# A change to a kernel

A Trainium2 kernel in raw Bass. Each change is traced through the code before it is run; then its result is given, and at the end why.

## The inputs

From the reference program:

~~~python
D_MODEL = 1024
BATCH = 1
SEQ = 512
DEPTH = 2
DEC_BATCH = 8
DEC_SEQ = 16
PAST_LEN = 256
CHUNK = 64
WINDOW = 128
WINDOW_CHUNKS = WINDOW // CHUNK
H_A = 8
KV_A = 2
G_A = H_A // KV_A
HD_A = 64
H_B = 8
Q_LORA = 384
KV_LORA = 256
NOPE_B = 64
ROPE_B = 32
HALF_B = ROPE_B // 2
V_B = 64
ROPE_THETA = 10000.0
N_BUCKETS = 32
MAX_DISTANCE = 128
D_FF = int(math.ceil(8 * D_MODEL / 3 / 256)) * 256
EPS = 1e-6
QBLOCK = 128
NEG = -1e30
SPLITS = [H_A * HD_A, KV_A * HD_A, KV_A * HD_A, Q_LORA, KV_LORA, ROPE_B, D_MODEL, D_MODEL]
D_IN = sum(SPLITS)
SPLIT_IDX = [int(i) for i in np.cumsum(SPLITS)[:-1]]
kernel_name = 'hybrid_swa_sink_mla_streaming_step'
_drawn_inputs = setup_inputs
def setup_inputs(seed: int = 0) -> dict:
    key = jax.random.key(seed)
    ks = jax.random.split(key, 24)
    def nrm(i, shape, scale):
        return jax.random.normal(ks[i], shape, jnp.float32) * scale
    wrows = min(WINDOW, PAST_LEN)
    return {
        'x_prompt': nrm(0, (BATCH, SEQ, D_MODEL), 1.0),
        'x_sample': nrm(1, (DEC_BATCH, DEC_SEQ, D_MODEL), 1.0),
        'cache_a_k': nrm(2, (DEPTH, DEC_BATCH, wrows, KV_A, HD_A), 1.0),
        'cache_a_v': nrm(3, (DEPTH, DEC_BATCH, wrows, KV_A, HD_A), 1.0),
        'cache_b_ckv': nrm(4, (DEPTH, DEC_BATCH, PAST_LEN, KV_LORA), 1.0),
        'cache_b_kpe': nrm(5, (DEPTH, DEC_BATCH, PAST_LEN, ROPE_B), 1.0),
        'rel_table': nrm(6, (N_BUCKETS, H_A), 0.5),
        'g_mix': 1.0 + nrm(7, (DEPTH, D_MODEL), 0.01),
        'w_in': nrm(8, (DEPTH, D_MODEL, D_IN), D_MODEL ** -0.5),
        'sink_a': nrm(9, (DEPTH, H_A), 0.5),
        'g_cq': 1.0 + nrm(10, (DEPTH, Q_LORA), 0.01),
        'w_uq': nrm(11, (DEPTH, Q_LORA, H_B * (NOPE_B + ROPE_B)), Q_LORA ** -0.5),
        'g_ckv': 1.0 + nrm(12, (DEPTH, KV_LORA), 0.01),
        'w_ukv': nrm(13, (DEPTH, KV_LORA, H_B * (NOPE_B + V_B)), KV_LORA ** -0.5),
        'w_oa': nrm(14, (DEPTH, H_A * HD_A, D_MODEL), (H_A * HD_A) ** -0.5),
        'w_ob': nrm(15, (DEPTH, H_B * V_B, D_MODEL), (H_B * V_B) ** -0.5),
        'w_out': nrm(16, (DEPTH, D_MODEL, D_MODEL), D_MODEL ** -0.5),
        'g_ffn': 1.0 + nrm(17, (DEPTH, D_MODEL), 0.01),
        'w_gate': nrm(18, (DEPTH, D_MODEL, D_FF), D_MODEL ** -0.5),
        'w_up': nrm(19, (DEPTH, D_MODEL, D_FF), D_MODEL ** -0.5),
        'w_down': nrm(20, (DEPTH, D_FF, D_MODEL), D_FF ** -0.5),
        'g_final': 1.0 + nrm(21, (D_MODEL,), 0.01),
    }
def setup_inputs(seed=0):
    import zlib
    import numpy as np
    out = dict(_drawn_inputs(seed))
    spreads = {}
    factors = {'g_mix': 5.52,
     'sink_a': 64.0,
     'g_cq': 8.0,
     'g_ckv': 5.74,
     'g_ffn': 5.419,
     'g_final': 30.078}
    for name, (base, spread) in spreads.items():
        noise = np.random.default_rng([zlib.crc32(name.encode()), seed]).standard_normal(out[name].shape)
        drawn = base * np.exp(spread * noise) if base else spread * noise
        out[name] = __import__('jax').numpy.asarray(drawn.astype(out[name].dtype))
    for name, factor in factors.items():
        out[name] = (out[name] * factor).astype(out[name].dtype)
    return out
~~~

## The kernel

This version passes the check below. Parts that the changes do not touch are left out, as marked.

~~~python
import math
from contextlib import ExitStack
import numpy as np
import concourse.bass as bass
from concourse import mybir
F32 = mybir.dt.float32
F32R = mybir.dt.float32r
ALU = mybir.AluOpType
ACT = mybir.ActivationFunctionType
AX = mybir.AxisListType
P = 128
D_MODEL, DEPTH = 1024, 2
SEQ, DEC_BATCH, DEC_SEQ, PAST = 512, 8, 16, 256
CHUNK, WINDOW = 64, 128
KV_A, G_A, HD_A = 2, 4, 64
H_B, NOPE, ROPE, V_B = 8, 64, 32, 64
Q_LORA, KV_LORA = 384, 256
D_FF = 2816
# ... lines 19 to 22 left out
HALF = T // 2
KD = D_MODEL // P
KQ, KC = Q_LORA // P, KV_LORA // P
N_CHUNK = SEQ // CHUNK
N_QT = SEQ // P
QK_B = NOPE + ROPE
SCALE_A, SCALE_B = HD_A**-0.5, QK_B**-0.5
SEEN = PAST - (PAST // CHUNK - 1) * CHUNK
KEYS_A = SEEN + DEC_SEQ
KEYS_B = PAST + DEC_SEQ
REL = 192
FF_PASSES = [5, 4, 4, 4, 5]
FF_LEAD = 4
PAIRS = D_FF // P - FF_LEAD
KH = KD // 2
A11, S2, A12, S3, S1, A22, S4 = range(7)
N_IN = 12
GATES = 2 * KD
GATES_A = 1 + N_CHUNK // 2 + DEC_BATCH // 4
# ... lines 42 to 45 left out
UNIT_MERGE = UNIT_GB + GATES - GATES_A + 1
# ... lines 47 to 50 left out
TILE_UQ = N_IN
# ... lines 52 to 59 left out
TILES = TILE_DOWN + KD * len(FF_PASSES)
# ... lines 61 to 66 left out
CREDIT = 2
J_A, J_SA, J_B, J_SB = 0, N_CHUNK, N_CHUNK + DEC_BATCH, N_CHUNK + DEC_BATCH + N_QT * H_B
JOBS = J_SB + DEC_BATCH
O_SA, O_B = N_CHUNK, N_CHUNK + DEC_BATCH
O_SB = O_B + N_QT
# ... lines 72 to 81 stand in the diff
        return GATE_B + 5, j - J_B - 2 * H_B, 1
    if j >= J_SB:
        return GATES - 2, j - J_SB, 1
# ... lines 85 to 90 left out
    return part[0] if part and part[1] + part[2] == KD else None
def gate_unit(g, block=0):
    if g < GATES_A:
# ... lines 94 to 100 stand in the diff
def nhi_count(l, k, n):
    return l * 4 * KH + 2 * LOW_ORDER.index((k, 2 * ((n - 1) // 2))) + (n - 1) % 2 + 1
def pass_pairs(p):
# ... lines 104 to 168 left out
def build(nc, io):
    with ExitStack() as ctx:
# ... lines 171 to 179 left out
        def sem(name):
            return ctx.enter_context(nc.semaphore(name))
# ... lines 182 to 214 left out
        vwin = at("vwin", [P, N_CHUNK, P], F32, B0 + 24 * T)
# ... lines 216 to 226 left out
        va_c = at("va_c", [KEYS_A, DEC_BATCH, P], F32, D0 + 2048)
# ... lines 228 to 238 left out
        pT = at("pT", [P, 2, 512], F32, H0 + 4096)
# ... lines 240 to 297 left out
        acc = ctx.enter_context(nc.psum_tensor("acc", [P, 2, 2, 512], F32))
        psS = ctx.enter_context(nc.psum_tensor("psS", [P, 2, 512], F32))
        psU = ctx.enter_context(nc.psum_tensor("psU", [P, 2, 512], F32))
        psT, psO = psU[:, 0, :], psU[:, 1, :]
        bank = [psS[:, 0, :], psS[:, 1, :], psT, psO]
# ... lines 303 to 314 left out
        acc_full, s_evac = sem("acc_full"), sem("evacuated")
# ... lines 316 to 330 left out
        s_scored, s_maxed, s_exped, s_probs = sem("scored"), sem("maxed"), sem("exped"), sem("probs_ready")
        s_turned, s_pT, s_pv, s_o = sem("probs_turned"), sem("pT_copied"), sem("pv_done"), sem("o_copied")
# ... lines 333 to 350 left out
        s_p1, s_u2, s_u3, s_c22, s_last_two = sem("p1_copied"), sem("u2_ready"), sem("u3_ready"), sem("c22_ready"), sem("c21_c12_ready")
        s_silu_a, s_silu_b, s_times, s_ahi = sem("silu_first"), sem("silu_second"), sem("act_times"), sem("act_hi_ready")
        dve_chain = sem("dve_chain")
# ... lines 354 to 360 stand in the diff
            return acc[:, m % 2, :, 0:HALF]
        def rows_of(t, k, n):
            return t[k % 2][:, 2 * n:2 * n + 2, :]
# ... lines 364 to 369 left out
        def wait_alone(engine, sem_, value):
            engine.wait_ge(sem_, value)
            engine.sem_inc(waits_counted, 1)
        block = ctx.enter_context(nc.Block())
        @block.sync
        def _(sp):
# ... lines 376 to 404 left out
            sp.dma_start(io["rel_rows"].rearrange("h (q r) -> h q r", r=REL),
                         rel_row[:, :].unsqueeze(1).to_broadcast([8, CHUNK, REL])).then_inc(rel_stored, 16)
            load(AHEAD_RAW, AHEAD_RAW % 2)
            sp.wait_ge(rel_stored, 16)
            for h in range(8):
                bands = io["rel_rows"][h, CHUNK - 1:CHUNK - 1 + CHUNK * (REL - 1)].rearrange("(q r) -> q r", r=REL - 1)
                hh = h % 2
                sp.dma_start(bias_p[hh * CHUNK:(hh + 1) * CHUNK, h // 2, :], bands[:, 0:WINDOW]).then_inc(bias_loaded, 16)
                sp.dma_start(bias_s[h * DEC_SEQ:(h + 1) * DEC_SEQ, :], bands[0:DEC_SEQ, 0:KEYS_A]).then_inc(bias_loaded, 16)
            for l in range(DEPTH):
                for n in range(AHEAD_RAW + (1 if l == 0 else 0), AHEAD_RAW + 4):
                    load(l * UNITS + n, n % 2)
                sp.wait_ge(s_evac, l * TILES + (CREDIT + 1))
                sp.dma_start(ka_c[:, :, :], io["ka_c"][l]).then_inc(acache_loaded, 16)
                sp.dma_start(va_c[0:SEEN, :, :], io["va_c"][l]).then_inc(acache_loaded, 16)
# ... lines 420 to 423 left out
                def store_gate(g):
                    sp.wait_ge(s_sig, l * GATES + (g + 1))
                    sp.dma_start(io["gates"][l * GATES + g], gate[:, g % 2, :]).then_inc(gates_stored[g % 2], 16)
                for n in range(N_IN + 2, UNIT_UQ + 3):
# ... lines 428 to 430 left out
                    if n == N_IN + 6:
                        wait_alone(sp, s_kpe, l + 1)
                        sp.wait_ge(s_evac, l * TILES + (CREDIT + N_IN))
# ... lines 434 to 454 left out
                sp.wait_ge(s_evac, l * TILES + (CREDIT + TILE_MERGE))
# ... lines 456 to 460 left out
                for b in range(DEC_BATCH):
                    s = b % 4
                    if b >= 4:
                        sp.wait_ge(s_scored, l * JOBS + (J_SB + b - 3))
                    sp.dma_start(cb_t[:, s, :, 0:PAST], io["cb_t"][l * DEC_BATCH + b]).then_inc(bcache_loaded[s], 16)
                    sp.dma_start(cb_p[0:ROPE, s, 0:PAST], io["cb_p"][l * DEC_BATCH + b]).then_inc(bcache_loaded[s], 16)
                    if b == 0 or b >= 4:
                        sp.wait_ge(s_pv, l * JOBS + (J_SB + b - 3 if b else J_SB))
# ... lines 469 to 477 left out
                def gates_back(c):
# ... lines 479 to 482 left out
                    for q in range(2):
                        sp.wait_ge(gates_stored[q], l * (8 * GATES) + 16 * (c + 1))
                        sp.dma_start(tmp[2 * (c % 2) + q][:, :], io["gates"][l * GATES + (2 * c + q)]).then_inc(gates_in[c % 2], 16)
# ... lines 486 to 525 left out
        def _(pool):
# ... lines 527 to 544 left out
            def sums(l, i):
# ... lines 546 to 548 left out
                src = raw[raw_of(i)]
# ... lines 550 to 576 left out
        def _(act):
            sqr, sqt = Signal(s_sq, 5 + 2 * KD, KD), Signal(s_sqrt, 4)
            def high(l, k, i=None, each=0, cols=KD * P, tiles_done=None):
                slot, pair = k % 2, k // 2
                loaded = l * (16 * UNITS // 2) + 16 * (pair + 1)
                used = l * UNITS + k
                if i is not None:
                    loaded, used = loaded + i * (8 * each), used + i * each
                act.wait_ge(w_loaded[slot], loaded)
                if tiles_done is None:
                    act.wait_ge(w_started, used)
                else:
                    act.wait_ge(acc_full, l * TILES + tiles_done)
                act.activation(w_hi[:, slot, 0:cols], w_raw[:, slot, 0:cols], ACT.Copy).then_inc(s_w_hi, 1)
# ... lines 591 to 636 left out
            def lead_root(l):
# ... lines 638 to 642 left out
                act.activation(two(rstd[:, :]), psS[:, :, 0:HALF], ACT.Copy).then_inc(s_lead_copied, 1)
                high(l, UNIT_FF + 2)
            def lead_silu(l, t):
                act.wait_ge(s_evac, l * TILES + (CREDIT + TILE_FF + 2 * t + 1))
                act.activation(half_p1[0][:, :], half_p1[0][:, :], ACT.Silu).then_inc(s_silu, 1)
            def lead_high(l, t):
                act.wait_ge(s_evac, l * TILES + (CREDIT + TILE_FF + 2 * t + 2))
# ... lines 650 to 741 left out
            def exps(l, j, parts, width, src, with_sink):
                act.wait_ge(s_maxed, l * JOBS + (j + 1))
                s = j % 2
                for i in range(parts):
                    last = act.activation(width(probs, s, i), src(i), ACT.Exp, bias=nm[:, s, i:i + 1],
# ... lines 747 to 750 left out
            def turn(l, j, pieces):
                act.wait_ge(s_turned, l * JOBS + (j + 1))
                for rows, cols in pieces:
                    last = act.activation(pT[0:rows, j % 2, cols], psT[0:rows, cols], ACT.Copy)
                last.then_inc(s_pT, 1)
            def out_copy(l, j, dst, src):
                act.wait_ge(s_pv, l * JOBS + (j + 1))
                act.activation(dst, src, ACT.Copy).then_inc(s_o, 1)
            def exp_a(l, j):
                if j < J_SA:
                    lo = CHUNK if j == 0 else 0
                    part = lambda t, s, i: free3(t[:, s, :])[:, i, lo:]
                    exps(l, j, 4, part, lambda i: part(probs, j % 2, i), True)
                else:
                    part = lambda t, s, i: t[:, s, 0:KEYS_A]
                    exps(l, j, 1, part, lambda i: probs[:, j % 2, 0:KEYS_A], True)
            def turn_a(l, j):
                rows = CHUNK if j == 0 else P
                turn(l, j, [(rows, slice(0, 512))] if j < J_SA else [(KEYS_A, slice(0, P))])
            def out_a(l, j):
# ... lines 771 to 781 stand in the diff
                exps(l, j, 1, lambda t, s, i: t[:, s, 0:nk], lambda i: score_bank(j)[:, 0:nk], False)
            def turn_b(l, j):
                if j < J_SB:
                    turn(l, j, [(P, slice(0, ((j - J_B) // H_B + 1) * P))])
                else:
                    turn(l, j, [(P, slice(0, PAST)), (DEC_SEQ, slice(PAST, PAST + P))])
            def out_b(l, j):
                if j < J_SB:
                    t, h = divmod(j - J_B, H_B)
                    if h == H_B - 1:
                        out_copy(l, j, obT[:, :, t * P:(t + 1) * P], free3(psO))
                else:
                    b = j - J_SB
                    out_copy(l, j, o_lat[:, :, :, b * DEC_SEQ:(b + 1) * DEC_SEQ],
                             psO[:, 0:KC * P].rearrange("p (a h q) -> p a h q", a=KC, q=DEC_SEQ))
# ... lines 797 to 802 stand in the diff
                    if j + 1 < last:
                        exp(l, j + 1)
                    if j == first and lead == GATE_B:
                        high(l, gate_unit(lead) + 1)
                    turn(l, j)
                    if j == first:
                        sigmoid(l, lead)
                    else:
                        out(l, j - 1)
                        if gate_ended(j - 1) is not None:
                            sigmoid(l, gate_ended(j - 1))
                    if gate_started(j) is not None:
                        high(l, gate_unit(gate_started(j)) + 1)
                out(l, last - 1)
                if gate_ended(last - 1) is not None:
                    sigmoid(l, gate_ended(last - 1))
            for l in range(DEPTH):
                sqr.layer(l)
                sqt.layer(l)
                for m in range(N_IN):
                    if m == 0:
                        act.wait_ge(acc_full, l * TILES + 1)
                        high(l, AHEAD_HI)
                        for j in range(2):
                            act.wait_ge(acc_full, l * TILES + (j + 1))
                            act.activation(two(cq_raw[:, j, :]), acc2(j), ACT.Copy).then_inc(s_evac, 1)
                        root(l, 0, psS, rstd, D_MODEL, 1 + AHEAD_HI)
                    elif m == 1:
                        act.wait_ge(s_cq_scaled, l * 2 + 1)
                        sqr.fire(act.activation(sum_c[:, :], cq_raw[:, 0, :], ACT.Square))
                    elif m in (2, 3):
                        if m == 2:
                            act.wait_ge(s_cq_scaled, l * 2 + 2)
                        else:
                            act.wait_ge(s_evac, l * TILES + (CREDIT + m))
                        sqr.fire(act.activation(sq[:, (m - 1) % 2, :], cq_raw[:, m - 1, :], ACT.Square))
                    elif m == 4:
                        act.wait_ge(stat_done, l * 4 + 2)
                    if m in (4, 5):
                        act.wait_ge(s_evac, l * TILES + (CREDIT + m))
# ... lines 843 to 845 left out
                    if 1 < m < N_IN - 1:
                        high(l, m + AHEAD_HI)
                    if m == 4:
                        root(l, 1, psS, rstd_q, Q_LORA)
                for r in range(4):
                    act.wait_ge(s_vprep, l * 4 + (r + 1))
                    if r < 2:
                        act.activation(vwin[:, 4 * r:4 * r + 4, :], free3(bank[r]), ACT.Copy).then_inc(s_vprep_c, 1)
                    else:
# ... lines 855 to 861 stand in the diff
                        high(l, UNIT_UQ + u + 1)
                    if t >= 2:
                        act.wait_ge(acc_full, l * TILES + (TILE_UQ + t + 1))
                        act.activation(two(qB[0:NOPE, 2 * (t - 2) + 1, :]), acc2(t)[NOPE:P], ACT.Copy,
                                       scale=SCALE_B).then_inc(s_nope, 1)
                high(l, UNIT_UKV + 1)
                for c in range(H_B // 2):
                    act.wait_ge(acc_full, l * TILES + (TILE_UK + c + 1))
                    act.activation(kB[0:NOPE, 2 * c + 1, :], acc[NOPE:P, c % 2, 0, :], ACT.Copy).then_inc(s_kcopy, 1)
                high(l, UNIT_GB)
                jobs(l, J_B, J_SB, exp_b, turn_b, out_b, GATE_B)
                high(l, gate_unit(GATE_SB) + 1)
                for r in range(8):
                    if r == 4:
                        high(l, gate_unit(GATE_SB) + 2)
# ... lines 877 to 890 left out
                act.activation(obT[:, :, SEQ:T], free3(psS[:, 0, :]), ACT.Copy).then_inc(s_obs_c, 1)
# ... lines 892 to 899 left out
                act.wait_ge(gates_stored[0], l * (8 * GATES) + 8 * GATES)
                act.wait_ge(gates_stored[1], l * (8 * GATES) + 8 * GATES)
                for c in range(KD):
                    high(l, UNIT_OUT + c + AHEAD_HI)
                    act.wait_ge(s_evac, l * TILES + (CREDIT + TILE_OUT + c + 1))
# ... lines 905 to 914 left out
                if True:
                    if l == DEPTH - 1:
# ... lines 917 to 919 left out
                        for c in range(KD):
                            if c < KD - 2:
                                high(l, unit + c + 2, cols=n_k * P)
                            for n, (t0, t1) in enumerate([(0, T)] if c < KD - 1 else [(0, CUT), (CUT, T)]):
                                if c < KD - 1:
                                    act.wait_ge(s_evac, l * TILES + (CREDIT + tile + c + 1))
# ... lines 926 to 934 left out
                    else:
                        for c in range(KD):
                            high(l, unit + c + 2, cols=(n if c < KD - 2 else KD) * P)
                            act.wait_ge(s_evac, l * TILES + (CREDIT + tile + c + 1))
# ... lines 939 to 952 left out
            def copy_spread(part):
                t0, t1 = RANGES[part]
                act.wait_ge(s_spread_again, part + 1)
                act.activation(rstd[:, t0:t1], acc[:, 0, part, 0:t1 - t0], ACT.Copy).then_inc(spread_copied, 1)
# ... lines 957 to 965 left out
        def _(pe):
            def unit_ready(n):
                pe.wait_ge(s_w_lo, n + 1)
            def tile_free(m):
                pe.wait_ge(s_evac, m + 1)
            def reduce_sum(src, dst):
                for half in range(2):
                    last = pe.matmul(dst[:, half, 0:HALF], ones[:, :], src[:, half * HALF:(half + 1) * HALF],
                                     start=True, stop=True)
                last.then_inc(stat_done, 1)
            def bias_table():
                pe.wait_ge(table_loaded, 32)
                pe.matmul(psU[0:8, 0, 0:REL], table[:, :], onehot[:, :], start=True, stop=True).then_inc(rel_done, 1)
            pe.wait_ge(consts_made, 2)
            def score_a(l, j):
                s = j % 2
                if j >= J_SA:
                    wait_alone(pe, s_maxed, l * JOBS + (j - 1))
                elif j >= 2:
                    pe.wait_ge(s_maxed, l * JOBS + (j - 1))
                if j < J_SA:
                    c = j
                    for g in range(KV_A):
                        r = slice(g * HD_A, (g + 1) * HD_A)
                        for pp in range(2):
                            q = qA[r, (2 * c + pp) * P:(2 * c + pp + 1) * P]
                            k0, k1 = (0, CHUNK) if c == 0 else ((c - 1) * CHUNK, (c + 1) * CHUNK)
                            col = pp * P
                            last = pe.matmul(window_bank(s, g)[:, col + P - (k1 - k0):col + P], q, kT[r, k0:k1],
                                             start=True, stop=True, skip_group_check=True)
                else:
                    b = j - J_SA
                    t0 = SEQ + b * DEC_SEQ
                    for g in range(KV_A):
                        r = slice(g * HD_A, (g + 1) * HD_A)
                        q = qA[r, 4 * t0:4 * (t0 + DEC_SEQ)]
                        pe.matmul(psS[r, s, 0:SEEN], q, ka_c[r, b, :], start=True, stop=True, skip_group_check=True)
                        last = pe.matmul(psS[r, s, SEEN:KEYS_A], q, kT[r, t0:t0 + DEC_SEQ], start=True, stop=True,
                                         skip_group_check=True)
                last.then_inc(s_scored, 1)
            def turn_a(l, j):
                if j == 0:
                    wait_alone(pe, s_probs, l * JOBS + (j + 1))
                else:
                    pe.wait_ge(s_probs, l * JOBS + (j + 1))
                    pe.wait_ge(s_pT, l * JOBS + j)
                s = j % 2
                if j < J_SA:
                    lo = CHUNK if j == 0 else 0
                    for i in range(4):
                        last = pe.transpose(psT[0:P - lo, i * P:(i + 1) * P], probs[:, s, i * P + lo:(i + 1) * P], ident[:, :])
                else:
                    last = pe.transpose(psT[0:KEYS_A, 0:P], probs[:, s, 0:KEYS_A], ident[:, :])
# ... lines 1019 to 1035 stand in the diff
                if j == J_B + 2:
                    pe.wait_ge(s_evac, l * TILES + (CREDIT + TILE_MERGE))
                if j - 4 >= (J_SB if j >= J_SB else J_B):
                    pe.wait_ge(s_exped, l * JOBS + (j - 3))
                if j < J_SB:
                    t, h = divmod(j - J_B, H_B)
# ... lines 1042 to 1053 left out
                last.then_inc(s_scored, 1)
            def turn_b(l, j):
                pe.wait_ge(s_probs, l * JOBS + (j + 1))
                if j >= 1:
                    pe.wait_ge(s_pT, l * JOBS + j)
                s = j % 2
                n = (j - J_B) // H_B + 1 if j < J_SB else KC
# ... lines 1061 to 1065 left out
            def pv_heads(l, j):
                t, h = divmod(j - J_B, H_B)
                pe.wait_ge(s_pT, l * JOBS + (j + 2))
                if h == 0:
                    pe.wait_ge(s_o, l * O_GROUPS + (O_B + t))
                for i in range(t + 1):
                    for s in range(2):
                        r = slice(s * V_B, (s + 1) * V_B)
                        last = pe.matmul(psO[r, (h // 2) * P:(h // 2 + 1) * P], vB[:, i, (h + s) * V_B:(h + s + 1) * V_B],
                                         pT[:, s, i * P:(i + 1) * P], start=i == 0, stop=i == t, skip_group_check=True)
                        if i == t:
                            last.then_inc(s_pv, 1)
            def pv_b(l, j):
                pe.wait_ge(s_pT, l * JOBS + (j + 1))
# ... lines 1080 to 1082 left out
                if b > 0:
                    pe.wait_ge(s_o, l * O_GROUPS + (O_SB + b))
                for a in range(KC):
                    out = psO[:, a * P:(a + 1) * P]
                    for i in range(KC):
                        pe.matmul(out, cb_v[:, b % 4, i, a * P:(a + 1) * P], pT[:, s, i * P:(i + 1) * P],
                                  start=i == 0, stop=False, skip_group_check=True)
                    last = pe.matmul(out, cvn[:, b, a * P:(a + 1) * P], pT[:, s, PAST:PAST + P],
                                     start=False, stop=True, skip_group_check=True)
# ... lines 1092 to 1098 stand in the diff
                    new = k == 0 or gate_unit(g, k) != gate_unit(g, k - 1)
                    if new:
                        unit_ready(l * UNITS + gate_unit(g, k))
                    whi, wlo = w_hi[:, slot, k * P:(k + 1) * P], w_lo[:, slot, k * P:(k + 1) * P]
                    for w, x, s0, s1 in ((whi, h_hi, k == 0, False), (whi, h_lo, False, False), (wlo, h_hi, False, k == KD - 1)):
                        for half in range(2):
                            last = pe.matmul(acc[:, gate_acc(g), half, 0:HALF], w, x[:, k, half * HALF:(half + 1) * HALF],
                                             start=s0, stop=s1)
                            if new:
                                last.then_inc(w_started, 1)
# ... lines 1109 to 1114 stand in the diff
                gate_blocks(l, lead, blocks)
                if first == J_SB:
                    pe.wait_ge(s_sprep_c, l * 8 + 8)
                turn(l, first)
                for j in range(first, last):
                    if j + ahead < last:
                        score(l, j + ahead)
                    g, k, n = gate_part(j) or (0, 0, 0)
                    before = (n + 1) // 2 if k else 0
                    if before:
                        gate_blocks(l, g, range(k, k + before))
                    pv(l, j)
                    if n > before:
                        gate_blocks(l, g, range(k + before, k + n))
                    if j + 1 < last:
                        turn(l, j + 1)
            def head_jobs(l):
                for j in range(J_B, J_B + 4):
                    score_b(l, j)
                gate_blocks(l, GATE_B, range(KD))
                turn_b(l, J_B)
                for j in range(J_B, J_SB, 2):
# ... lines 1137 to 1226 left out
            def passes(m, slot, blocks, starts, last_wait=None, between=None):
# ... lines 1228 to 1242 left out
            def down(l, p):
                unit, tile_ = UNIT_DOWN + KD * p, TILE_DOWN + KD * p
                seen = l * (D_FF // P) + sum(FF_PASSES[:p + 1])
                wait_alone(pe, s_act, seen - 1)
# ... lines 1247 to 1252 left out
            def two_tiles(l, unit, tile_, n_k, seen, early):
                for s, blocks in ((0, range(n_k - 1)), (1, range(early)), (0, range(n_k - 1, n_k)), (1, range(early, n_k))):
# ... lines 1255 to 1257 left out
                    elif s == 0:
                        pe.wait_ge(s_act, seen)
# ... lines 1260 to 1271 left out
            def product(l, i, o):
# ... lines 1273 to 1281 left out
                if o == A11 and i == 0:
                    pe.wait_ge(s_evac, l * TILES + (CREDIT + TILE_DOWN - 1))
# ... lines 1284 to 1286 left out
                elif o == A11 and now >= 2:
                    pe.wait_ge(s_silu_a, now - 1)
                    pe.wait_ge(s_last_two, now - 1)
                    if y == 0:
                        pe.wait_ge(s_evac, l * TILES + (CREDIT + TILE_DOWN + KD * sum(1 for j in range(i) if turn_of(j) is not None)))
                elif o == S1 and i == 0:
                    pe.wait_ge(s_evac, l * TILES + (CREDIT + TILE_DOWN))
# ... lines 1294 to 1307 left out
            def last_tiles(l, unit, tile_, n_k):
# ... lines 1309 to 1315 left out
                for part, (t0, t1) in enumerate([(0, CUT), (CUT, T)]):
                    for k in range(n_k):
                        whi, wlo = w_hi[:, s, k * P:(k + 1) * P], w_lo[:, s, k * P:(k + 1) * P]
                        for w, x, s0, s1 in ((whi, act_hi, k == 0, False), (whi, act_lo, False, False),
                                             (wlo, act_hi, False, k == n_k - 1)):
                            last = pe.matmul(acc[:, (tile_ + 1) % 2, part, 0:t1 - t0], w, x[:, k, t0:t1], start=s0, stop=s1)
                    last.then_inc(s_part, 1)
            for l in range(DEPTH):
                T0 = l * TILES
# ... lines 1325 to 1333 left out
                pe.wait_ge(s_evac, T0 + (CREDIT + KQ + KC + 3))
                pe.wait_ge(s_sqrt, l * 4 + 3)
                pe.wait_ge(const_loaded, 16 * 8)
                for r in range(4):
                    for i in range(4):
                        if r < 2:
                            c = 4 * r + i
                            t0 = max(c - 1, 0) * CHUNK
                            last = pe.transpose(bank[r][:, i * P:(i + 1) * P], vT[:, t0:t0 + P], ident[:, :])
                        else:
# ... lines 1344 to 1355 stand in the diff
                        pe.wait_ge(s_gate_evac, l * GATES + (GATES_A - 1 + t))
                    if first == 0:
                        unit_ready(l * UNITS + (UNIT_UQ + u))
                    tile_free(T0 + (TILE_UQ + t))
# ... lines 1360 to 1366 left out
                for c in range(H_B // 2):
                    m = TILE_UK + c
                    tile_free(T0 + m)
# ... lines 1370 to 1373 left out
                    for k in range(KC):
                        b = c * KC + k
                        whi, wlo = w_hi[:, ks, b * P:(b + 1) * P], w_lo[:, ks, b * P:(b + 1) * P]
                        for w, x, s0, s1 in ((whi, c_hi, k == 0, False), (whi, c_lo, False, False), (wlo, c_hi, False, k == KC - 1)):
                            last = pe.matmul(acc[:, m % 2, 0, :], w, x[:, k, :], start=s0, stop=s1)
# ... lines 1379 to 1400 left out
                pe.wait_ge(s_o, l * O_GROUPS + O_SB)
# ... lines 1402 to 1422 left out
                pe.wait_ge(s_o, l * O_GROUPS + O_GROUPS)
# ... lines 1424 to 1431 left out
                wait_alone(pe, s_gate_evac, l * GATES + (GATES - 1))
                with pe.Fori(0, KD // 2) as i:
                    for cc in range(2):
                        unit_ready(l * UNITS + i * 2 + (UNIT_MERGE + cc))
                        for br in range(2):
                            pe.wait_ge(s_osplit, l * 8 + (4 * br + 4))
                            if br == 1:
                                pe.wait_ge(s_gate_evac, l * GATES + GATES)
# ... lines 1440 to 1477 left out
        def _(dve):
# ... lines 1479 to 1514 left out
            for n in range(CREDIT):
                dve.memset(nm[:, 0, n:n + 1], 0.0).then_inc(s_evac, 1)
                dve.wait_ge(s_evac, n + 1)
# ... lines 1518 to 1550 left out
                then(s, dve.tensor_tensor(total[:, :], total[:, :], sq[:, i % 2, :], ALU.add))
            def after(v):
                dve.wait_ge(dve_chain, v)
            def window_step(l, a, b):
                if a is not None:
                    s, lo = a % 2, CHUNK if a == 0 else 0
                    dve.wait_ge(s_scored, l * JOBS + (a + 1))
                    if a < J_SA:
                        n, v, sink = 4, free3(probs[:, s, :])[:, :, lo:], sink_p[:, l, :]
                        for g in range(KV_A):
                            q = slice(2 * g, 2 * g + 2)
                            scored = chain.fire(dve.scalar_tensor_tensor(
                                v[:, q], free3(window_bank(s, g)[:, 0:2 * P])[:, :, lo:], SCALE_A, bias_p[:, q, lo:],
                                ALU.mult, ALU.add))
                    else:
                        n, v, sink = 1, probs[:, s, 0:KEYS_A], sink_s[:, l, :]
                        scored = chain.fire(dve.scalar_tensor_tensor(v, psS[:, s, 0:KEYS_A], SCALE_A, bias_s[:, :],
                                                                     ALU.mult, ALU.add))
                if b is not None:
                    sb, nb = b % 2, 4 if b < J_SA else 1
                    dve.wait_ge(s_exped, l * JOBS + (b + 1))
                    summed = chain.fire(dve.tensor_tensor(rd[:, sb, 0:nb], den[:, sb, 0:nb], se[:, sb, 0:nb], ALU.add))
                if a is not None:
                    after(scored)
                    maxed = chain.fire(dve.tensor_reduce(nm[:, s, 0:n], v, AX.X, ALU.max, negate=True))
                if b is not None:
                    after(summed)
                    inverted = chain.fire(dve.reciprocal(rd[:, sb, 0:nb], rd[:, sb, 0:nb]))
                if a is not None:
                    after(maxed)
                    least = chain.fire(dve.scalar_tensor_tensor(nm[:, s, 0:n], sink, -1.0, nm[:, s, 0:n], ALU.mult, ALU.min))
                if b is not None:
                    after(inverted)
                    if nb == 4:
                        lo = CHUNK if b == 0 else 0
                        v = free3(probs[:, sb, :])[:, :, lo:]
                        prb.fire(dve.tensor_tensor(v, v, rd[:, sb, :].unsqueeze(2).to_broadcast([P, 4, P - lo]), ALU.mult))
                    else:
                        v = probs[:, sb, 0:KEYS_A]
                        prb.fire(dve.tensor_scalar(v, v, rd[:, sb, 0:1], None, ALU.mult))
                if a is not None:
                    after(least)
                    mxd.fire(dve.tensor_tensor(sd[:, s, 0:n], sink, nm[:, s, 0:n], ALU.add))
            def lat_step(l, a, b):
                def keys(j):
                    return KEYS_B if j >= J_SB else ((j - J_B) // H_B + 1) * P
                if a is not None:
                    if J_SB <= a < JOBS - 3:
                        new_columns(l, a + 3 - J_SB)
                    dve.wait_ge(s_scored, l * JOBS + (a + 1))
                    if a < J_SB:
                        hidden = chain.fire(dve.memset(score_bank(a)[0:CHUNK, keys(a) - CHUNK:keys(a)], NEG))
                if b is not None:
                    sb = b % 2
                    dve.wait_ge(s_exped, l * JOBS + (b + 1))
# ... lines 1606 to 1614 left out
            def new_columns(l, b):
                s, t0 = b % 4, SEQ + b * DEC_SEQ
                if b >= 4:
                    dve.wait_ge(s_scored, l * JOBS + (J_SB + b - 3))
                then(chain, dve.tensor_copy(cb_t[:, s, :, PAST:KEYS_B], ckvT[:, :, t0:t0 + DEC_SEQ]))
                then(newc, dve.tensor_copy(cb_p[0:ROPE, s, PAST:KEYS_B], kpeT[NOPE:QK_B, t0:t0 + DEC_SEQ]))
            def gate_out(l, g):
                dve.wait_ge(gate_full, l * GATES + (g + 1))
# ... lines 1623 to 1628 stand in the diff
                    step(l, j + 1 if j + 1 < last else None, j)
                    if j == first:
                        gate_out(l, lead)
                    elif gate_ended(j - 1) is not None:
                        gate_out(l, gate_ended(j - 1))
                if gate_ended(last - 1) is not None:
                    gate_out(l, gate_ended(last - 1))
# ... lines 1636 to 1686 left out
            def mix_rows(l, k):
                n, src, dst = (l * KH + k) * 3, rows[k % 2], mixed[k % 2]
# ... lines 1689 to 1691 left out
                dve.tensor_tensor(dst[:, :, :].rearrange("p (a b) t -> p b a t", b=2)[:, 0],
                                  src[:, :, :].rearrange("p (a b) t -> p b a t", b=2)[:, 1], src[:, 0:2, :], ALU.subtract).then_inc(s_mixed, 1)
                dve.wait_ge(s_mixed, n + 1)
                dve.tensor_tensor(dst[:, 1, :], src[:, 3, :], dst[:, 0, :], ALU.subtract).then_inc(s_mixed, 1)
                dve.wait_ge(s_mixed, n + 2)
                dve.tensor_tensor(dst[:, 3, :], src[:, 2, :], dst[:, 1, :], ALU.subtract).then_inc(s_mixed, 1)
# ... lines 1698 to 1826 left out
            for l in range(DEPTH):
# ... lines 1828 to 1831 left out
                for j in range(2):
                    dve.wait_ge(s_evac, l * TILES + (CREDIT + j + 1))
# ... lines 1834 to 1855 left out
                for i, dst in enumerate([kT, vT]):
                    m = KQ + KC + 1 + i
                    fill(l, m)
                    then(evac, dve.tensor_tensor(two(dst[:, :]), acc2(m), two(rstd[:, :]), ALU.mult))
                    if i == 0:
                        invert(l, 2, rstd_c)
                for j in range(4):
                    m = KQ + KC + 3 + j
                    fill(l, m)
                    cut = HALF // CHUNK
                    for dst, half, t0, t1, q, sg in ((qA_p[:, 0:cut, j, :], 0, 0, HALF, CHUNK, chain),
                                                     (qA_p[:, cut:, j, :], 1, 0, SEQ - HALF, CHUNK, chain),
                                                     (qA_s[:, :, j, :], 1, SEQ - HALF, HALF, DEC_SEQ, evac)):
                        then(sg, dve.tensor_tensor(
                            dst, acc[:, m % 2, half, t0:t1].rearrange("p (c q) -> p c q", q=q),
# ... lines 1871 to 1874 left out
                        split(ckvT[:, j, 0:SEQ], c_hi[:, j, :], c_lo[:, j, :], csp)
                    for k in ((), (0,), (1, 2), ())[j]:
                        then(chain, dve.scalar_tensor_tensor(cq_raw[:, k, :], cq_raw[:, k, :], g_cq[:, l, k:k + 1],
# ... lines 1878 to 1884 stand in the diff
                    then(chain, dve.scalar_tensor_tensor(two(tmp[2 * half][:, :]), acc2(m), SCALE_B, two(rope_cos[:, :]),
                                                         ALU.mult, ALU.mult))
                    then(evac, dve.scalar_tensor_tensor(two(tmp[2 * half + 1][:, :]), acc2(m), rope_sign[:, 0:1],
# ... lines 1888 to 1897 left out
                for c in range(H_B // 2):
                    m = TILE_UK + c
                    fill(l, m)
                    then(evac, dve.tensor_copy(kB[0:NOPE, 2 * c, :], acc[0:NOPE, m % 2, 0, :]))
                for t in range(N_QT):
                    m = TILE_UV + t
                    fill(l, m)
                    then(evac, dve.tensor_copy(vB[:, t, :], acc[:, m % 2, 0, :]))
                jobs(l, J_B, J_SB, lat_step, GATE_B)
# ... lines 1907 to 1911 left out
                dve.wait_ge(s_pv, l * JOBS + J_SB)
# ... lines 1913 to 1940 left out
                def residual(c, m, k_sq, g, seen=None):
# ... lines 1942 to 1948 left out
                    dve.wait_ge(s_hhi, seen)
# ... lines 1950 to 2007 left out
def _weight_units(w_in, w_uq, w_ukv, w_oa, w_ob, w_out, w_gate, w_up, w_down):
    units = np.zeros((DEPTH * UNITS, P, KD, P), np.float32)
    pairs = np.zeros((DEPTH * PAIRS, P, 2, KD, P), np.float32)
    cut = np.cumsum([0, 512, 128, 128, Q_LORA, KV_LORA, ROPE, D_MODEL, D_MODEL])
# ... lines 2012 to 2137 left out
~~~

## The check

Each version is built for the chip and then run in the instruction-level simulator with its race detector on. The run must end, and the outputs must be finite and agree with the reference within bounds. A version can fail by a data race, a semaphore race, a deadlock, NaN or inf, wrong values, a read of memory that it has not written, or a refusal by the build. The simulator fills memory that was never written with NaN and refuses most reads of bytes that still belong to an earlier tile. The race detector takes semaphore waits and drains, with what follows from them, as order. Queue order serves between TensorE's matmuls and transposes, except in the row-tile case below; on another engine it does not order a compute instruction's write after an earlier compute instruction's read, whatever the distance. It also counts as data races, when nothing orders them, two engines on one PSUM bank and 32-partition quadrant, reads included; two matmuls from different row tiles of one tiling mode into one bank and quadrant; and two Pool instructions in which different Q7 cores both read or both write the same 16 partitions, the cores being counted from each operand's start partition. A wait on an engine's compute instruction covers its earlier compute instructions. Most reads of SBUF or PSUM bytes last written under another tensor's name are refused, padding included.

## Change 1, to the kernel above

~~~diff
--- before.py
+++ after.py
@@ -72,10 +72,6 @@
 O_GROUPS = O_SB + DEC_BATCH
 assert UNITS % 2 == 0 and TILES % 2 == 0 and UNIT_MERGE % 2 == 0
 def gate_part(j):
-    if j < J_SA:
-        return 1 + j // 2, 4 * (j % 2), 4
-    if j < J_B:
-        return 1 + N_CHUNK // 2 + (j - J_SA) // 4, 2 * ((j - J_SA) % 4), 2
     if j < J_B + 2 * H_B:
         return GATE_B + 1 + (j - J_B) // 4, 2 * ((j - J_B) % 4), 2
     if j < J_B + 3 * H_B:
@@ -94,7 +90,22 @@
         return N_IN + g
     return UNIT_GB + g - GATES_A + (g > GATE_SB or (g == GATE_SB and block >= KD // 2))
 def gate_acc(g):
-    return 1 if g in (GATES_A - 1, GATES - 1) else 0
+    return (g + 1) % 2 if g < GATES_A else int(g == GATES - 1)
+def window_fill(j):
+    p = (j - J_A) // 2
+    if j < J_SA:
+        g, k, cut = 1 + p, 0, 3
+        return (g, range(k, cut)) if j % 2 == 0 else (g, range(cut, KD))
+    p -= N_CHUNK // 2
+    g, k = 1 + N_CHUNK // 2 + p // 2, 4 * (p % 2) + 2 * (j % 2)
+    return g, range(k, k + 2)
+def window_ended(p):
+    if p <= N_CHUNK // 2:
+        return p
+    return 1 + N_CHUNK // 2 if p == N_CHUNK // 2 + 2 else None
+def window_started(p):
+    g, blocks = window_fill(2 * p)
+    return g if blocks[0] == 0 else None
 LOW_ORDER = [(k, n) for k in range(KH) for n in (0, 2)]
 def nlo_count(l, k, n):
     return l * 4 * KH + 2 * LOW_ORDER.index((k, 2 * ((n - 1) // 2))) + (n - 1) % 2 + 1
@@ -354,7 +365,10 @@
         waits_counted = sem("waits_counted")
         cache_out, new_out, y_out = sem("cache_rows_out"), sem("new_rows_out"), sem("y_out")
         def window_bank(s, g):
-            return psS[:, g, :] if s == 0 else acc[:, 1, g, :]
+            return psS[:, g, s * 2 * P:(s + 1) * 2 * P]
+        def window_out(j):
+            n = 4 * (CHUNK if j < J_SA else DEC_SEQ)
+            return slice(j % 2 * 2 * P, j % 2 * 2 * P + n)
         def score_bank(j):
             return psS[:, j % 2, :] if j % 4 < 2 else acc[:, 1, j % 2, :]
         def acc2(m):
@@ -771,11 +785,11 @@
                 if j < J_SA:
                     c = j
                     out_copy(l, j, oaT[:, :, c * CHUNK:(c + 1) * CHUNK],
-                             psO[:, 0:4 * CHUNK].rearrange("p (j q) -> p j q", q=CHUNK))
+                             psO[:, window_out(j)].rearrange("p (j q) -> p j q", q=CHUNK))
                 else:
                     t0 = SEQ + (j - J_SA) * DEC_SEQ
                     out_copy(l, j, oaT[:, :, t0:t0 + DEC_SEQ],
-                             psO[:, 0:4 * DEC_SEQ].rearrange("p (j q) -> p j q", q=DEC_SEQ))
+                             psO[:, window_out(j)].rearrange("p (j q) -> p j q", q=DEC_SEQ))
             def exp_b(l, j):
                 s = j % 2
                 nk = KEYS_B if j >= J_SB else ((j - J_B) // H_B + 1) * P
@@ -797,6 +811,19 @@
             def sigmoid(l, g):
                 act.wait_ge(s_gate_evac, l * GATES + (g + 1))
                 act.activation(gate[:, g % 2, :], gate[:, g % 2, :], ACT.Tanh, scale=0.5).then_inc(s_sig, 1)
+            def window_jobs(l):
+                for p in range(J_B // 2):
+                    exp_a(l, 2 * p)
+                    exp_a(l, 2 * p + 1)
+                    turn_a(l, 2 * p)
+                    if window_ended(p) is not None:
+                        sigmoid(l, window_ended(p))
+                    if window_started(p) is not None:
+                        high(l, gate_unit(window_started(p)) + 1)
+                    turn_a(l, 2 * p + 1)
+                    out_a(l, 2 * p)
+                    out_a(l, 2 * p + 1)
+                sigmoid(l, GATES_A - 1)
             def jobs(l, first, last, exp, turn, out, lead):
                 exp(l, first)
                 for j in range(first, last):
@@ -855,7 +882,7 @@
                         act.activation(va_c[SEEN:KEYS_A, 4 * (r - 2):4 * (r - 1), :], free3(bank[r])[0:DEC_SEQ],
                                        ACT.Copy).then_inc(s_vprep_c, 1)
                 high(l, N_IN + 1)
-                jobs(l, J_A, J_B, exp_a, turn_a, out_a, 0)
+                window_jobs(l)
                 act.wait_ge(new_out, l * 64 + 64)
                 for t, (u, block_) in enumerate(UQ_AT):
                     if block_ == 0:
@@ -1019,17 +1046,17 @@
                 last.then_inc(s_turned, 1)
             def pv_a(l, j):
                 wait_alone(pe, s_pT, l * JOBS + (j + 1))
-                if j >= 1:
-                    wait_alone(pe, s_o, l * O_GROUPS + j)
+                if j >= 2:
+                    wait_alone(pe, s_o, l * O_GROUPS + (j - 1))
                 s = j % 2
                 for g in range(KV_A):
                     r = slice(g * HD_A, (g + 1) * HD_A)
                     if j < J_SA:
                         nk = CHUNK if j == 0 else P
-                        last = pe.matmul(psO[r, 0:2 * P], vwin[0:nk, j, r], pT[0:nk, s, g * 2 * P:(g + 1) * 2 * P],
+                        last = pe.matmul(psO[r, window_out(j)], vwin[0:nk, j, r], pT[0:nk, s, g * 2 * P:(g + 1) * 2 * P],
                                          start=True, stop=True, skip_group_check=True)
                     else:
-                        last = pe.matmul(psO[r, 0:CHUNK], va_c[:, j - J_SA, r], pT[0:KEYS_A, s, r],
+                        last = pe.matmul(psO[r, window_out(j)], va_c[:, j - J_SA, r], pT[0:KEYS_A, s, r],
                                          start=True, stop=True, skip_group_check=True)
                 last.then_inc(s_pv, 1)
             def score_b(l, j):
@@ -1092,7 +1119,7 @@
                 last.then_inc(s_pv, 1)
             def gate_blocks(l, g, blocks):
                 if blocks[0] == 0:
-                    if g > 0:
+                    if g > 1:
                         pe.wait_ge(s_gate_evac, l * GATES + (g if gate_acc(g) == gate_acc(g - 1) else g - 1))
                 for k in blocks:
                     slot = gate_unit(g, k) % 2
@@ -1109,6 +1136,24 @@
                                 new = False
                 if blocks[-1] == KD - 1:
                     last.then_inc(gate_full, 1)
+            def window_jobs(l):
+                score_a(l, 0)
+                score_a(l, 1)
+                gate_blocks(l, 0, range(3, KD))
+                for j in range(0, J_B, 2):
+                    turn_a(l, j)
+                    gate_blocks(l, *window_fill(j))
+                    turn_a(l, j + 1)
+                    if j + 2 < J_B:
+                        score_a(l, j + 2)
+                        score_a(l, j + 3)
+                        pv_a(l, j)
+                        pv_a(l, j + 1)
+                        gate_blocks(l, *window_fill(j + 1))
+                    else:
+                        gate_blocks(l, *window_fill(j + 1))
+                        pv_a(l, j)
+                        pv_a(l, j + 1)
             def jobs(l, first, last, score, turn, pv, ahead, lead, blocks):
                 for j in range(first, first + ahead):
                     score(l, j)
@@ -1344,12 +1389,11 @@
                             t0 = SEQ + (4 * (r - 2) + i) * DEC_SEQ
                             last = pe.transpose(bank[r][0:DEC_SEQ, i * P:(i + 1) * P], vT[:, t0:t0 + DEC_SEQ], ident[:, :])
                     last.then_inc(s_vprep, 1)
-                pe.wait_ge(s_evac, T0 + (CREDIT + N_IN - 1))
+                pe.wait_ge(s_evac, T0 + (CREDIT + N_IN))
                 gate_blocks(l, 0, range(3))
-                pe.wait_ge(s_evac, T0 + (CREDIT + N_IN))
                 pe.wait_ge(s_vprep_c, l * 4 + 4)
                 pe.wait_ge(acache_loaded, l * 32 + 32)
-                jobs(l, J_A, J_B, score_a, turn_a, pv_a, 2, 0, range(3, KD))
+                window_jobs(l)
                 pe.wait_ge(s_cq, l * KQ + KQ)
                 for t, (u, first) in enumerate(UQ_AT):
                     if t < 2:
@@ -1623,6 +1667,14 @@
                 if g >= 2:
                     dve.wait_ge(gates_stored[g % 2], l * (8 * GATES) + 16 * (g // 2))
                 then(gev, dve.tensor_tensor(two(gate[:, g % 2, :]), acc2(gate_acc(g)), two(rstd[:, :]), ALU.mult))
+            def window_jobs(l):
+                for p in range(J_B // 2):
+                    window_step(l, 2 * p, None)
+                    window_step(l, 2 * p + 1, 2 * p)
+                    if window_ended(p) is not None:
+                        gate_out(l, window_ended(p))
+                    window_step(l, None, 2 * p + 1)
+                gate_out(l, GATES_A - 1)
             def jobs(l, first, last, step, lead):
                 step(l, first, None)
                 for j in range(first, last):
@@ -1878,7 +1930,7 @@
                                                              rstd_q[:, :], ALU.mult, ALU.mult))
                         split(cq_raw[:, k, :], cq_hi[:, k, :], cq_lo[:, k, :], cqr)
                 dve.wait_ge(bias_loaded, 16 * 16)
-                jobs(l, J_A, J_B, window_step, 0)
+                window_jobs(l)
                 for half in range(2):
                     m = TILE_UQ + half
                     fill(l, m)
~~~

### Trace

1. The hunks in diff order.
   - `gate_part`: loses its branches for window jobs (`j < J_B`).
   - `gate_acc`: gates below `GATES_A` alternate between the two `acc` halves. New helpers `window_fill`, `window_ended`, `window_started`.
   - `window_bank`: slot 1 moves from `acc[:, 1, g, :]` to columns 256:512 of `psS[:, g]`. `window_out` gives `psO` columns by job parity.
   - ACT `out_a`: reads `psO[:, window_out(j)]`.
   - ACT `window_jobs`: new order of exp, turn, out, `sigmoid`, `high`; call replaced.
   - PE `pv_a`: writes `window_out(j)`, and its `s_o` wait is one job looser.
   - PE `gate_blocks`: first wait only for `g > 1`.
   - PE `window_jobs`: new job order, in pairs. The `s_evac` waits before gate 0 merge into the stronger one; call replaced.
   - DVE `window_jobs`: new; call replaced.

2. Gate indices. With `N_CHUNK = 8`, `DEC_BATCH = 8`: `J_SA = 8`, `J_B = 16`, `GATES_A = 1 + 4 + 2 = 7`. `window_fill(0)` is gate 1 blocks 0..2, `window_fill(1)` blocks 3..7, and `window_fill(7)` ends gate 4. `window_fill(8)` has p = 4 - 4 = 0, so gate 5 blocks 0..1; jobs 9, 10, 11 give 2..3, 4..5, 6..7. Jobs 12..15 cover gate 6. `window_ended` returns 0..4 for p = 0..4, then 5 at p = 6, and gate 6 follows the loop. Every gate 0..6 is filled and drained once, in order.

3. Does the alternation of `acc` overwrite an undrained gate? Gate 0 takes half 1, gate 1 half 0; both follow `pe.wait_ge(s_evac, T0 + (CREDIT + N_IN))`, so all twelve input tiles are evacuated. Gate 2 (half 1) differs from gate 1, so it waits `s_gate_evac >= g - 1 = 1`: gate 0 drained. Gate 6 waits for 5, so gate 4 is drained. Afterwards UQ tile 0 waits `GATES_A - 1 + t = 6`: gate 5, the last user of half 0, is drained; tile 1 waits 7 for gate 6 in half 1. The relaxed `g > 1` closes on the merged `s_evac` wait.

4. Can the new order deadlock? First trip: PE issues scores 0 and 1, then finishes gate 0. DVE takes `window_step(0, None)` and raises `s_maxed` to 1; ACT `exp_a(0)` follows; DVE `window_step(1, 0)` needs `s_scored` 2 and `s_exped` 1, both available, and raises `s_probs`. `gate_out(0)` needs `gate_full` 1, which PE issues before `turn_a(0)`. PE then runs `turn_a(0)` and starts gate 1; ACT's `high(gate_unit(1) + 1)` needs `w_started` at its unit index, which gate 1's start supplies. Middle trip, j = 8: scores 8 and 9 follow `turn_a(7)`, which needs `s_probs` 8, from `window_step(None, 7)`, needing only `s_exped` 8. Last trip, j = 14: no further scores; `window_fill(15)` ends gate 6, and ACT's `out_a(14)` follows `turn_a(15)`, whose `s_turned` comes before `pv_a(14)`. No cycle shows.

5. Do the scores of the next pair overwrite undrained ones? `score_a(2)` itself waits only `s_maxed >= 1`. In the queue it follows `turn_a(1)`, whose `pe.wait_ge(s_probs, l * JOBS + (j + 1))` is 2. `s_probs` 2 is fired by DVE after its reads of jobs 0 and 1. So between pairs the DVE reads precede the new scores. This also orders the row-tile change at job 8: job 6 writes bank 0 from row tile 0 over all quadrants, and job 8's row tile 1 writes the upper half of bank 0 only after that wait.

6. Two row tiles in one bank inside a pair? Prompt scores use rows `r` of 64, and row tile g always writes `psS` bank g: job 0 and job 1 both send tile 0 to bank 0 and tile 1 to bank 1. Sample jobs send the two tiles to different partition halves `psS[r, s, ...]`. No clash.

7. Within a pair, may DVE read job 0 while PE writes job 1? Now `window_bank(0, 0)` is `psS[:, 0, 0:256]` and `window_bank(1, 0)` is `psS[:, 0, 256:512]`. One bank is 512 fp32, so both lie in one bank, over all 128 partitions. Before the change slot 1 lay in `acc[:, 1, g]`, another bank.
   - PE: `score_a(l, 0)` ends with `last.then_inc(s_scored, 1)`, then `score_a(l, 1)` follows at once. For j = 1 neither `if j >= J_SA` nor `elif j >= 2` is taken, so PE has no wait there.
   - DVE: `window_step(0, None)` does `dve.wait_ge(s_scored, l * JOBS + (a + 1))`, which is 1 in layer 0. It then reads `free3(window_bank(0, g)[:, 0:2 * P])`, g = 0 and 1.
   
   The count 1 is met when job 0's last matmul ends. Job 1's four matmuls then write banks 0 and 1 with nothing tying them to DVE's reads: DVE does not wait for `s_scored` 2 before them, and PE does not wait for `s_maxed` 1 before its writes.

8. Could another wait close it? The only one on the PE side in a later pair is for odd j: `score_a(3)` waits `s_maxed >= j - 1 = 2`, which is job 1, already finished. It does not cover job 2, which DVE reads at the same time. On the DVE side, `window_step(2p, None)` precedes `window_step(2p + 1, 2p)`, so the wait for the second score comes too late. The pattern repeats at p = 0, 1, 2, 3 in both layers. For sample jobs slot s selects bank s, so those are separate.
   The Trainium skill's PSUM page says that two engines on one bank and quadrant collide even at disjoint columns, and that the hardware does not arbitrate. The disjoint column halves therefore do not help.

9. The same question for `psO`. `window_out(0)` is columns 0:256 and `window_out(1)` 256:512 of one bank, `psU[:, 1]`. `pv_a(1)` waits `s_pT >= 2` and, since `j >= 2` is false, no `s_o`. ACT's `out_a(0)` waits `s_pv >= 1` and reads the bank on all partitions while `pv_a(1)` writes it. `pv_a(3)` waits `s_o >= 2`, job 1, not job 2. Here too PE and ACT meet in one bank unordered; sample jobs share the fault, with `window_out` at 0:64 and 256:320. The old wait `s_o >= j` had ordered exactly this.

10. Remaining buffers. `pT` and `probs` have two slots by parity; DVE's write of `probs` slot 0 for job 2 follows `s_scored` 3, issued after `turn_a(0)` on PE. `turn_a(1)` waits `s_pT >= 1` before overwriting `psT`. The initial `pv_a(0)` write to `psO` follows the `s_vprep_c` wait for the copies out of `bank[3]`. New operands are ordinary fp32 slices in one bank each, legal for their engines.

11. Ranking. The gate schedule and the wait graph hold. The first fault met is in layer 0: PE's `score_a(l, 1)` against DVE's reads of job 0 in `psS` banks 0 and 1, unordered on every schedule. The second is `pv_a` of the odd job against `out_a` of the even job in `psO`. Both are PSUM bank conflicts, so the forecast is a data race.

Verdict before the run: it fails with a data race (chance of passing: 4 in 100).

### Result

The version failed with a data race.

~~~text
PsumBankConflict: PSUM bank conflict (core 0): DVE READ(psS) and the earlier PE WRITE(psS) both use PSUM bank 4, partitions 0-31, and nothing orders them: the earlier instruction is PE instruction #623 and engine DVE is only synchronized with PE instructions through #621.
Prior Instruction I-5651 :  PE Matmult out=[dt.float32@psS_set+384:[[1024, 128], [1, 128]]] in=[dt.float32@kT_85_set:[[640, 64], [1, 128]], dt.float32@qA_83_set+384:[[2560, 64], [1, 128]]] start_tensor_calc=True stop_tensor_calc=True tile_size=(64, 128) tile_position=(0, 0) 
Current Instruction I-15721 : DVE TensorScalarPtr wait:S[scored]>=1 out=[dt.float32@probs_105_set+64:[[1024, 128], [128, 2], [1, 64]]] in=[dt.float32@psS_set+64:[[1024, 128], [128, 2], [1, 64]], 0.125, dt.float32@bias_p_66_set+64:[[512, 128], [128, 2], [1, 64]]] op0=AluOpType.mult reverse0=False op1=AluOpType.add reverse1=False apply_transpose=False is_tensor_scalar_addr=False is_scalar_tensor_tensor=True is_tensor_tensor_scan=False negate_second_output=False  update:S[dve_chain]++1
~~~

## Trying a fix

Step 7 found it: PE #623 is job 1's second group-0 matmul (`psS` +384, `qA` +384), while DVE's job 0 read waits only `scored` >= 1, covering #621. Readers must wait for the pair's odd job. Step 9's `psO` slip needs that too.

~~~diff
--- before.py
+++ after.py
@@ -769,5 +769,5 @@
                 last.then_inc(s_pT, 1)
             def out_copy(l, j, dst, src):
-                act.wait_ge(s_pv, l * JOBS + (j + 1))
+                act.wait_ge(s_pv, l * JOBS + (j + 2 - j % 2 if j < J_B else j + 1))
                 act.activation(dst, src, ACT.Copy).then_inc(s_o, 1)
             def exp_a(l, j):
@@ -1599,5 +1599,5 @@
                 if a is not None:
                     s, lo = a % 2, CHUNK if a == 0 else 0
-                    dve.wait_ge(s_scored, l * JOBS + (a + 1))
+                    dve.wait_ge(s_scored, l * JOBS + (a + 2 - a % 2 if a < J_SA else a + 1))
                     if a < J_SA:
                         n, v, sink = 4, free3(probs[:, s, :])[:, :, lo:], sink_p[:, l, :]
~~~

DVE now reads a prompt pair's scores after both are written, and the next pair's scores follow `s_probs`. ACT reads `psO` after both products; the next pair's `s_pT` waits cover those reads. PE issues both odd jobs without needing the delayed readers: `score_a(1)` has no wait, and `pv_a` needs `s_pT` from the earlier `turn_a`. The remaining risk is a hidden fault in the gates or the left-out lines, so passing is likely. Chance of passing: 86 in 100.

The patched version passed the check.

The run confirms that the two longer waits suffice for the check; the patched version was not run on a chip. The patch cures both bank conflicts and keeps the packing. It gives up the intended overlap inside a pair: DVE's reads with odd prompt scores, ACT's even copy with the odd product. No run tested the `psO` hunk alone. "without needing the delayed readers" holds only inside a pair: `pv_a(3)` waits for job 1's copy through `s_o`.

## Why change 1 failed

The deciding rule is in the message and on the PSUM page of the Trainium skill: two engines on one bank and quadrant conflict, at disjoint columns too. Before the change, slot 1 of the scores lay in `acc[:, 1, g, :]`, another bank, and `pv_a` waited for `s_o` at j, so each product followed the copy before it.

By that page a run on a chip goes wrong when the accesses overlap: an error status and mostly wrong data for the reader. That is not run here.

The trace in hindsight. The forecast was right. Step 7 decided it.

Two slips are in step 4. It names the trip j = 8 for scores 8 and 9; PE's `window_jobs` issues them in the trip j = 6, after `turn_a(7)` as the step says. It also says `window_step(None, 7)` is "needing only `s_exped` 8". That call has `after(summed)` and `after(inverted)` too, which DVE's own earlier instructions meet. DVE also reaches it only past `gate_out(3)`, which waits for `gate_full` 4 and for gate 1 to be stored; PE ends gate 3 with `window_fill(5)`, before `turn_a(7)`, so the no-deadlock finding stands.

Step 9's second fault was not shown by a run of its own, since the check stopped earlier. The patched version does not have it: ACT's copies wait for the pair's second `s_pv`, and the next pair's `pv_a` waits on `s_pT`, which ACT raises after those copies. The passing run supports step 4's finding of no cycle: it keeps the same instruction order, and each wait is at least as strong as in the failing version.

To carry over. When two slots are packed into one PSUM bank and share a 32-partition quadrant, check that each access by one engine is ordered against each access by another. Between the reader of the first slot and the writer of the second, either may wait for the other; disjoint columns give no protection.
